# A change to a kernel

A Trainium2 kernel in raw Bass. Each change is traced through the code before it is run; then its result is given, and at the end why.

## The inputs

From the reference program:

~~~python
D_MODEL = 1024
BATCH = 1
SEQ = 256
DEPTH = 4
CHUNK = 64
N_MIXERS = 3
EPS = 1e-6
DSA_HEADS = 16
DSA_HEAD_DIM = D_MODEL // DSA_HEADS
IDX_HEADS = 8
IDX_DIM = 64
TOPK_MAX = 256
Q_BLOCK = CHUNK
DSA_IN = 3 * D_MODEL + IDX_HEADS * IDX_DIM + IDX_DIM + IDX_HEADS
NEG_INF = -1e30
RWKV_HEAD = 64
RWKV_HEADS = D_MODEL // RWKV_HEAD
LORA_DECAY = 64
LORA_A = 64
LORA_GATE = 128
GN_EPS = 64e-5
S5_GROUP = 16
S5_GROUPS = D_MODEL // S5_GROUP
S5_STATE = 64
DT_MIN = 1e-3
DT_MAX = 1e-1
D_FF = 2816
CONV_W = 3
N_A = (DEPTH + 2) // 3
N_B = (DEPTH + 1) // 3
N_C = DEPTH // 3
kernel_name = 'hybrid_dsa_rwkv7_s5_convffn'
~~~

The reference program's inputs, by name, type and shape:

~~~text
x: float32 [1, 256, 1024]
norm_mix: float32 [4, 1024]
norm_ffn: float32 [4, 1024]
dsa_w_in: float32 [2, 1024, 3656]
dsa_q_norm: float32 [2, 64]
dsa_k_norm: float32 [2, 64]
dsa_kidx_norm: float32 [2, 64]
dsa_w_out: float32 [2, 1024, 1024]
rwkv_mu: float32 [1, 6, 1024]
rwkv_w_rkv: float32 [1, 3, 1024, 1024]
rwkv_w0: float32 [1, 1024]
rwkv_w1: float32 [1, 1024, 64]
rwkv_w2: float32 [1, 64, 1024]
rwkv_a0: float32 [1, 1024]
rwkv_a1: float32 [1, 1024, 64]
rwkv_a2: float32 [1, 64, 1024]
rwkv_g1: float32 [1, 1024, 128]
rwkv_g2: float32 [1, 128, 1024]
rwkv_k_k: float32 [1, 1024]
rwkv_k_a: float32 [1, 1024]
rwkv_r_k: float32 [1, 16, 64]
rwkv_ln_g: float32 [1, 1024]
rwkv_ln_b: float32 [1, 1024]
rwkv_w_out: float32 [1, 1024, 1024]
s5_a_re: float32 [1, 64, 64]
s5_a_im: float32 [1, 64, 64]
s5_log_step: float32 [1, 64]
s5_b_re: float32 [1, 64, 64, 16]
s5_b_im: float32 [1, 64, 64, 16]
s5_c_re: float32 [1, 64, 16, 64]
s5_c_im: float32 [1, 64, 16, 64]
s5_d: float32 [1, 1024]
s5_w_glu: float32 [1, 1024, 2048]
s5_b_glu: float32 [1, 2048]
ffn_w_up: float32 [4, 1024, 5632]
ffn_conv_w: float32 [4, 3, 5632]
ffn_conv_b: float32 [4, 5632]
ffn_w_down: float32 [4, 2816, 1024]
~~~

## The kernel

This version passes the check below. Parts that the changes do not touch are left out, as marked.

~~~python
from contextlib import ExitStack
import numpy as np
import concourse.bass as bass
from concourse import mybir
ALU = mybir.AluOpType
ACT = mybir.ActivationFunctionType
AX_X = mybir.AxisListType.X
F32 = mybir.dt.float32
F32R = mybir.dt.float32r
P = 128
D = 1024
T = 256
# ... lines 13 to 23 left out
FC = F // P
# ... lines 25 to 30 left out
ROUND = 6
# ... lines 32 to 68 left out
        self.sem, self.n = sem, 0
# ... lines 70 to 73 left out
class Plan:
# ... lines 75 to 84 left out
    def weights(self, key, dmas=1, split=False):
        if split:
            self.split[key] = len(self.split_tiles)
            self.split_tiles.append(key)
            if key[1] != "v" and key[1:2] + key[3:] != ("down", 2):
# ... lines 90 to 98 left out
def make_plan(layers):
# ... lines 100 to 107 left out
    for L in layers:
# ... lines 109 to 128 left out
        simple([(L, "up", i) for i in range(2 * FC // 2)], split=True)
        for m in range(4):
            for g in range(3):
                plan.weights((L, "down", m, g), split=True)
            for b in range(2):
                plan.fill((L, "down", m, b), DOWN_BANKS[m] + b)
            for g in range(3):
                plan.used[(L, "down", m, g)] = (("down_part", L), 2 * m + g + 1) if g < 2 else \
                    ("bank_full", plan.bank[(L, "down", m, 1)])
    return plan
def trunk(nc, A, out, layers=(0, 1, 2, 3)):
    plan = make_plan(layers)
    ctx = ExitStack()
    with ctx:
        sems = {}
        def sem(*name):
            if name not in sems:
                sems[name] = ctx.enter_context(nc.semaphore("_".join(str(x) for x in name)))
            return sems[name]
# ... lines 148 to 183 left out
        def col(name, i=0, r=0):
            i += PAR[name][0]
            return par[:, i:i + 1] if isinstance(r, int) else par[:, bass.ds(r * ROUND + i, 1)]
        def bank_of(key):
            return banks[plan.bank[key][0]]
        def wait_full(eng, key, more=0):
            b, n = plan.bank[key]
            eng.wait_ge(sem("bank_full", b), more + n)
        per_layer = dict(tap2_done=2 * FC, tap1_done=2 * FC, taps_done=2 * FC, silu_done=FC // 2,
                         inner_ready=FC // 2, inner_rounded=FC // 2, gated_done=FC // 2, down_part=8, scaled=2,
# ... lines 194 to 197 left out
        mlp_names = ("tap2_done", "tap1_done", "taps_done", "silu_done", "inner_ready", "inner_rounded", "gated_done",
                     "down_part", "scaled")
        def since(name, L):
            if name not in per_layer:
                return 0
            earlier = [x for x in layers if x < L and (name in mlp_names or x % 3 == 0)]
            return per_layer[name] * len(earlier)
# ... lines 205 to 207 left out
        hT = slot_view(16, DC, T)
        sq = [slot_view(8, DC, T), slot_view(13, DC, T)]
        def updates(L, ffn=0):
            return 4 * (1 + 2 * layers.index(L) + ffn)
        freed = {}
        for L in layers:
            if L % 3 == 0:
                for i in range(4):
                    freed[(L, "q", i)] = (("q_raw", L), i + 1)
                    freed[(L, "k", i)] = (("k_raw", L), i + 1)
                    freed[(L, "v", i)] = (("v_ready", L), i + 1)
                for i in range(2):
                    freed[(L, "i", i)] = (("qi_ready", L), i + 1)
                freed[(L, "s", 0)] = (("ki_raw", L), 2)
            if L % 3 == 1:
                for i in range(4):
                    for n, s in enumerate("krv"):
                        freed[(L, s, i)] = (("rkv_ready", L), 4 * n + i + 1)
                    freed[(L, "w", i)] = (("wa_ready", L), 2 * i + 2)
                    freed[(L, "a", i)] = (("wa_ready", L), 8 + 2 * i + 2)
                    freed[(L, "g", i)] = (("g_ready", L), i + 1)
                freed[(L, "lora1", 0)] = (("lora_ready", L), 3)
            if L % 3 == 2:
                for m in range(4):
                    freed[(L, "glu", 2 * m)] = (("glu_ready", L), m + 1)
                    freed[(L, "glu", 2 * m + 1)] = (("glu_gate", L), 2 * m + 2)
            else:
                for m in range(4):
                    freed[(L, "o", m)] = (("x_ready",), updates(L) + m + 1)
            for j in range(FC // 2):
                freed[(L, "up", 2 * j)] = (("taps_done", L), 4 * j + 2)
                freed[(L, "up", 2 * j + 1)] = (("taps_done", L), 4 * j + 4)
            for m in range(4):
                for b in range(2):
                    freed[(L, "down", m, b)] = (("x_ready",), updates(L, 1) + m + 1)
        by_fill = {v: k for k, v in plan.bank.items()}
        def wait_free(pe, key):
            b, n = plan.bank[key]
            if n > 1:
                name, value = freed[by_fill[(b, n - 1)]]
                done, offset = signal(name)
                pe.wait_ge(done, value + offset)
        PER_ROUND = ROUND // NSLOT * 16
        def landed(eng, key, r=0):
            _, slot, count = plan.tile[key]
            eng.wait_ge(sem("weights_in", slot), r * PER_ROUND + count)
            return ring[:, slot, :].rearrange("p (k n) -> p k n", n=TILE)
        def wait_used(eng, key, r=0):
            name, at = plan.used[key]
            if name == "bank_full":
                eng.wait_ge(sem("bank_full", at[0]), r + at[1])
            else:
                done, offset = signal(name)
                eng.wait_ge(done, at + offset)
        def wait_half(eng, key, r=0):
            if key in plan.half:
                eng.wait_ge(sem("tile_half"), r * ROUND + plan.half[key])
            elif key[1] == "down":
                wait_full(eng, (key[0], "down", key[2], 0))
            else:
                wait_used(eng, key, r)
        def half_done(key, mm, last_of_first):
            if last_of_first and key in plan.half:
                mm.then_inc(sem("tile_half"), 1)
        def rows_of(key):
            return min(DC, FC - key[3] * DC) if key[1] == "down" else DC
        def split_part(key, b, w):
            n = plan.split[key] % NSPLIT
            k = rows_of(key)
            return w[:, 0:k, b * P:(b + 1) * P], w_high[n][:, b, 0:k, :], w_low[n][:, b, 0:k, :]
        def round_weights(act, key, *blocks, r=0):
            n = plan.split[key]
            w = landed(act, key, r)
            for b in blocks or range(2):
                if n >= NSPLIT:
                    (wait_used if b else wait_half)(act, plan.split_tiles[n - NSPLIT], r)
                raw, high, _ = split_part(key, b, w)
                act.activation(high, raw, ACT.Copy).then_inc(sem("w_rounded", b), 1)
        def rest_of_weights(eng, key, b, r=0):
            n = plan.split[key]
# ... lines 288 to 293 stand in the diff
            if n < len(plan.split_tiles) and (plan.split_tiles[n][0] == key[0] or plan.split_tiles[n][0] % 3 == 0):
                split(eng, plan.split_tiles[n], *block, r=r)
        def split_weights(pe, key, b, r=0):
            n = plan.split[key]
            pe.wait_ge(sem("w_split", b), r * ROUND + n + 1)
            return w_high[n % NSPLIT][:, b], w_low[n % NSPLIT][:, b]
        def product(pe, out_, lhs, rhs, start, stop):
            pe.matmul(out_, lhs[0], rhs[0], start=start, stop=False, skip_group_check=True)
            pe.matmul(out_, lhs[0], rhs[1], start=False, stop=False, skip_group_check=True)
            return pe.matmul(out_, lhs[1], rhs[0], start=False, stop=stop, skip_group_check=True)
        def norm_squares(act, n):
            for m in range(4):
                if m == (3 if n else 0):
                    act.activation(warm[:, n:n + 1], eps[:, 0:1], ACT.Sqrt)
                act.wait_ge(sem("x_ready"), 4 * n + m + 1)
                square_pair(act, n, m)
        def square_pair(act, n, m):
            act.activation(sq[n % 2][:, 2 * m:2 * m + 2, :], xT[:, 2 * m:2 * m + 2, :],
                           ACT.Square).then_inc(sem("squares"), 1)
        def gain_col(n, c):
            return col("norm_ffn" if n % 2 else "norm_mix", layers[n // 2] * DC + c)
        def round_early(act, n, m):
            if n and m == 3:
                act.activation(warm[:, n:n + 1], eps[:, 0:1], ACT.Sqrt)
            act.wait_ge(sem("x_ready"), 4 * n + m + 1)
            for c in (2 * m, 2 * m + 1):
                act.activation(early_parts[n % 2][0][:, c, :], xT[:, c, :], ACT.Identity,
                               scale=gain_col(n, c)).then_inc(sem("early_rounded"), 1)
            if n:
                square_pair(act, n, m)
        def split_early(dve, n, m):
            first = DC * h_splits(n)
            for c in (2 * m, 2 * m + 1):
                high, low = (x[:, c, :] for x in early_parts[n % 2])
                dve.wait_ge(sem("early_rounded"), first + c + 1)
                dve.scalar_tensor_tensor(out=low, in0=xT[:, c, :], scalar=gain_col(n, c), in1=high.bitcast(F32),
                                         op0=ALU.mult, op1=ALU.subtract).then_inc(sem("early_split"), 1)
        def add_squares(dve, n, m):
            if m == 0:
                return
            total = sq[n % 2][:, 0:2, :]
            dve.wait_ge(sem("squares"), 4 * n + m + 1)
            if m > 1:
                dve.wait_ge(sem("squares_added"), 3 * h_splits(n) + m - 1)
            dve.tensor_tensor(total, total, sq[n % 2][:, 2 * m:2 * m + 2, :], ALU.add).then_inc(sem("squares_added"), 1)
        def early_ready(pe, n, c):
            pe.wait_ge(sem("early_split"), DC * h_splits(n) + c + 1)
            if n and c == MEAN_AT:
                early_mean(pe, n)
        def early_mean(pe, n):
            pe.wait_ge(sem("squares_added"), 3 * (h_splits(n) + 1))
            for i in range(2):
                mm = pe.matmul(banks[7][:, 0:T], mean_all[:, :], sq[n % 2][:, i, :], start=i == 0, stop=i == 1)
            mm.then_inc(sem("mean_square"), 1)
        MEAN_AT = 4
        def norm_mean(pe, n):
            idle_turns(pe, 22)
            for c in range(DC):
                if c % 2 == 0:
                    pe.wait_ge(sem("squares"), 4 * n + c // 2 + 1)
                mm = pe.matmul(banks[7][:, 0:T], mean_all[:, :], sq[n % 2][:, c, :], start=c == 0, stop=c == DC - 1)
            mm.then_inc(sem("mean_square"), 1)
            idle_turns(pe, 30)
        def idle_turns(pe, n):
            for _ in range(n):
                pe.transpose(banks[6][:, 0:P], ident[:, :], ident[:, :])
        def norm_root(act, n):
            act.wait_ge(sem("mean_square"), n + 1)
            act.activation(rstd[:, :], banks[7][:, 0:T], ACT.Sqrt, bias=eps[:, 0:1]).then_inc(sem("root"), 1)
        def norm_scale(dve, n, gain, L, then=lambda c: None):
            dve.wait_ge(sem("root"), n + 1)
            dve.wait_ge(vector_step.sem, vector_step.mark(dve.reciprocal(rstd[:, :], rstd[:, :])))
            for c in range(DC + 1):
                if c < DC:
                    dve.scalar_tensor_tensor(out=hT[:, c, :], in0=xT[:, c, :], scalar=col(gain, L * DC + c),
                                             in1=rstd[:, :], op0=ALU.mult, op1=ALU.mult).then_inc(sem("h_ready"), 1)
                then(c)
                if c and splits_h(n):
                    dve.wait_ge(sem("h_rounded"), DC * h_splits(n) + c)
                    dve.tensor_tensor(x_low[:, c - 1, :], hT[:, c - 1, :], x_high[:, c - 1, :].bitcast(F32),
                                      ALU.subtract).then_inc(sem("h_split"), 1)
        def splits_h(n):
            return n % 2 == 1 or layers[n // 2] % 3 == 0
        def h_splits(n):
            return sum(splits_h(m) for m in range(n))
        def norm_round(act, n, key):
            for c in range(DC):
                wait_h(act, n, c)
                act.activation(x_high[:, c, :], hT[:, c, :], ACT.Copy).then_inc(sem("h_rounded"), 1)
                if c == 0:
                    ahead(round_weights, act, key)
        def norm_index(L, ffn):
            return 2 * layers.index(L) + ffn
        def wait_h(eng, n, c=DC - 1):
            eng.wait_ge(sem("h_ready"), DC * n + c + 1)
        def wait_split_h(pe, n, c=DC - 1):
            pe.wait_ge(sem("h_split"), DC * h_splits(n) + c + 1)
        def project(pe, key, x, ready=None, halfway=None):
            wait_free(pe, key)
            parts = {}
            for k, b in chunks_and_blocks(DC, ready):
                if ready and b == 0:
                    ready(k)
                if halfway and (k, b) == (0, 1):
                    halfway()
                if b not in parts:
                    parts[b] = split_weights(pe, key, b) if key in plan.split else landed(pe, key)
                out_, start, stop = bank_of(key)[:, b * T:(b + 1) * T], k == 0 and (b == 0 or not ready), k == DC - 1
                if key in plan.split:
                    mm = product(pe, out_, (parts[b][0][:, k, :], parts[b][1][:, k, :]), (x[0][:, k, :], x[1][:, k, :]),
                                 start, stop)
                    half_done(key, mm, b == 0 and k == DC - 1)
                else:
                    mm = pe.matmul(out_, parts[b][:, k, b * P:(b + 1) * P], x[:, k, :], start=start, stop=stop,
                                   skip_group_check=True)
            mm.then_inc(sem("bank_full", plan.bank[key][0]), 1)
        def chunks_and_blocks(n, as_ready):
            if as_ready:
                return [(k, b) for k in range(n) for b in range(2)]
            return [(k, b) for b in range(2) for k in range(n)]
        def project_tokens(pe, key, x, halfway):
            wait_free(pe, key)
            split_weights(pe, key, 0)
            split_weights(pe, key, 1)
            n = plan.split[key] % NSPLIT
            for b in range(TT):
                if b:
                    halfway()
                tok = slice(b * P, (b + 1) * P)
                for k in range(DC):
                    mm = product(pe, bank_of(key)[:, b * TILE:(b + 1) * TILE], (x[0][:, k, tok], x[1][:, k, tok]),
                                 (w_high[n][:, :, k, :], w_low[n][:, :, k, :]), k == 0, k == DC - 1)
            mm.then_inc(sem("bank_full", plan.bank[key][0]), 1)
        def add_residual(dve, L, s):
            for m in range(4):
                if m < 3:
                    ahead(rest_of_weights, dve, (L, s, m), 0)
                wait_full(dve, (L, s, m))
                pair = xT[:, 2 * m:2 * m + 2, :]
                dve.tensor_tensor(pair, pair, bank_of((L, s, m))[:, :].rearrange("p (a b) -> p a b", a=2),
                                  ALU.add).then_inc(sem("x_ready"), 1)
                dve.wait_ge(sem("x_ready"), updates(L) + m + 1)
                split_early(dve, norm_index(L, 1), m)
                add_squares(dve, norm_index(L, 1), m)
            ahead(rest_of_weights, dve, (L, s, 3), 0)
        def add_down(dve, L):
            for m in range(4):
# ... lines 441 to 446 stand in the diff
                    wait_full(dve, (L, "down", m, b))
                pair = xT[:, 2 * m:2 * m + 2, :]
                sums = psum[:, DOWN_BANKS[m]:DOWN_BANKS[m] + 2, :]
                if m < 3:
                    vector_step.mark(dve.tensor_tensor(pair, pair, sums[:, :, T:2 * T], ALU.add))
                    dve.wait_ge(vector_step.sem, vector_step.n)
                dve.tensor_tensor(pair, pair, sums[:, :, 0:T], ALU.add).then_inc(sem("x_ready"), 1)
                if before_dsa(L):
                    dve.wait_ge(sem("x_ready"), updates(L, 1) + m + 1)
                    split_early(dve, norm_index(L, 1) + 1, m)
                    add_squares(dve, norm_index(L, 1) + 1, m)
            ahead(rest_of_weights, dve, (L, "down", 3, 2), 0)
        def wait_slot(sp, key, r=0):
            n = plan.tile[key][0] - NSLOT
            if n >= 0:
                old = plan.tiles[n]
                if old in plan.split:
                    for b in range(2):
                        sp.wait_ge(sem("w_split", b), r * ROUND + plan.split[old] + 1)
                else:
                    wait_used(sp, old)
        def send(sp, key, pieces, r=0):
            slot = plan.tile[key][1]
            wait_slot(sp, key, r)
            dst = ring[:, slot, :].rearrange("p (k n) -> p k n", n=TILE)
            for place, src in pieces(dst):
                sp.dma_start(place, src).then_inc(sem("weights_in", slot), 16)
        def rows(w, c0, k0=0, kn=DC, cn=TILE):
            v = w.rearrange("(k p) n -> p k n", p=P)
            cols = slice(c0, c0 + cn) if isinstance(c0, int) else bass.ds(c0, cn)
            return v[:, k0:k0 + kn, cols]
        def send_plain(sp, key, w, c0):
            send(sp, key, lambda dst: [(dst, rows(w, c0))])
        def send_dsa(sp, L):
            w = A["dsa_w_in"][L // 3]
            for i in range(2):
                send_plain(sp, (L, "i", i), w, 3 * D + i * TILE)
            c = 3 * D + IDX_HEADS * HALF
            send(sp, (L, "s", 0), lambda dst: [(dst[:, :, 0:HALF], rows(w, c, cn=HALF)),
                                               (dst[:, :, HALF:P], rows(w, c, cn=HALF)),
                                               (dst[:, :, P:P + IDX_HEADS], rows(w, c + HALF, cn=IDX_HEADS))])
            for s in "kqv":
                for i in range(4):
                    send_plain(sp, (L, s, i), w, "qkv".index(s) * D + i * TILE)
            for i in range(4):
                send_plain(sp, (L, "o", i), A["dsa_w_out"][L // 3], i * TILE)
        UP_TILES = FC
        LOOPED = UP_TILES // ROUND - 1
        REST = ROUND * (LOOPED + 1)
        def send_mlp(sp, L):
            up, down = A["ffn_w_up"][L], A["ffn_w_down"][L]
            def up_tile(k, r=0):
                c0 = k % 2 * F + k // 2 * TILE
                send(sp, (L, "up", k), lambda dst: [(dst, rows(up, c0 + r * (ROUND // 2 * TILE)))], r)
            for k in range(ROUND):
                up_tile(k)
            with sp.Fori(0, LOOPED) as r:
                for k in range(ROUND, 2 * ROUND):
                    up_tile(k, r)
            for k in range(REST, UP_TILES):
                up_tile(k)
            for m in range(4):
                for g in range(3):
                    kn = rows_of((L, "down", m, g))
                    send(sp, (L, "down", m, g),
                         lambda dst: [(dst[:, 0:kn, :], rows(down, m * TILE, g * DC, kn))])
        conv = work[:, 9:11, :].rearrange("p a b -> p (a b)")[:, 0:3 * 1024].rearrange(
            "p (j h c t) -> p j h c t", j=3, h=2, c=2)
        gated = work[:, 10:12, :].rearrange("p a b -> p (a b)")[:, 1024:2560].rearrange(
            "p (j c t) -> p j c t", j=3, c=2)
        def over_up_tiles(eng, pair):
            for j in range(ROUND // 2):
                pair(j, 0)
            with eng.Fori(0, LOOPED) as r:
                for j in range(ROUND // 2, ROUND):
                    pair(j, r)
            for j in range(REST // 2, UP_TILES // 2):
                pair(j, 0)
        PJ = ROUND // 2
        def before_s5(L):
            return L + 1 in layers and (L + 1) % 3 == 2
        def before_dsa(L):
            return L + 1 in layers and (L + 1) % 3 == 0
        def mlp_pe(pe, L):
            n = norm_index(L, 1)
            early = early_parts[1]
            def pair(j, r):
                for h in range(2):
                    key = (L, "up", 2 * j + h)
                    if j >= PJ:
                        name, value = freed[(L, "up", 2 * j + h - ROUND)]
                        done, offset = signal(name)
                        pe.wait_ge(done, r * (4 * PJ) + (value + offset))
# ... lines 540 to 545 left out
                        if first and b == 0:
                            early_ready(pe, n, c) if j == 0 else wait_split_h(pe, n, c)
                        if b not in parts:
                            parts[b] = split_weights(pe, key, b, r)
                        mm = product(pe, banks[bank][:, b * T:(b + 1) * T], (parts[b][0][:, c, :], parts[b][1][:, c, :]),
                                     (high[:, c, :], low[:, c, :]), c == 0 and (b == 0 or not first), c == DC - 1)
                        half_done(key, mm, b == 0 and c == DC - 1)
                    mm.then_inc(sem("bank_full", bank), 1)
                if before_s5(L) and j == UP_TILES // 2 - 2:
                    s5_turn_a(pe)
                if before_s5(L) and j == UP_TILES // 2 - 1:
                    s5_turn_c(pe)
            over_up_tiles(pe, pair)
            for m in range(4):
                for g in range(3):
                    if m == 0:
                        pe.wait_ge(sem("inner_ready"), min(4 * (g + 1), FC // 2) + since("inner_ready", L))
                    kn = rows_of((L, "down", m, g))
                    for b in range(2):
                        key = (L, "down", m, b)
                        bank = plan.bank[key][0]
                        if g == 0:
                            wait_free(pe, key)
                        high, low = split_weights(pe, (L, "down", m, g), b)
                        for k in range(kn):
                            c = g * DC + k
                            first, last = g == 0 and k == 0, g == 2 and k == kn - 1
                            if m < 3:
                                pe.matmul(banks[bank][:, :], high[:, k, :], inner[:, :, c, :], start=first, stop=False,
                                          skip_group_check=True)
                                mm = pe.matmul(banks[bank][:, 0:T], low[:, k, :], inner_high[:, c, :], start=False,
                                               stop=last, skip_group_check=True)
                            else:
                                mm = product(pe, banks[bank][:, 0:T], (high[:, k, :], low[:, k, :]),
                                             (inner_high[:, c, :], inner_low[:, c, :]), first, last)
                        half_done((L, "down", m, g), mm, b == 0)
                        if g == 2:
                            mm.then_inc(sem("bank_full", bank), 1)
                    if g < 2:
                        mm.then_inc(sem("down_part"), 1)
        def mlp_act(act, L):
            def round_inner(j, r):
                act.wait_ge(sem("gated_done"), r * PJ + (j + 1 + since("gated_done", L)))
                act.activation(inner_high[:, at(2 * j, r), :], gated[:, j % 3], ACT.Copy).then_inc(sem("inner_rounded"), 1)
            def pair(j, r):
                if j == 0:
                    ahead(round_weights, act, (L, "up", 1))
                for h in range(2):
                    key = (L, "up", 2 * j + h)
                    if j:
                        ahead(round_weights, act, key, 0, r=r)
                        wait_full(act, key, r)
                    else:
                        act.wait_ge(sem("scaled"), h + 1 + since("scaled", L))
                    for b in range(2):
                        c = h * FC + 2 * j + b
                        act.activation(conv[:, j % 3, h, b, :], bank_of(key)[:, b * T:(b + 1) * T], ACT.Identity,
                                       bias=col("ffn_conv_b", c + L * 2 * FC, r),
                                       scale=col("ffn_conv_w", c + (L * 3 + 2) * 2 * FC, r)).then_inc(sem("tap2_done"), 1)
                    if j:
                        ahead(round_weights, act, key, 1, r=r)
                act.wait_ge(sem("taps_done"), r * (4 * PJ) + (4 * j + 2 + since("taps_done", L)))
                act.activation(conv[:, j % 3, 0], conv[:, j % 3, 0], ACT.Silu).then_inc(sem("silu_done"), 1)
                if j:
                    round_inner(j - 1, r)
            over_up_tiles(act, pair)
            round_inner(UP_TILES // 2 - 1, 0)
            for m in range(4):
                for g in range(3):
                    if (m, g) != (3, 2):
                        ahead(round_weights, act, (L, "down", m, g))
                    if before_s5(L):
                        s5_exponentials(act, 3 * m + g)
                if before_dsa(L):
                    round_early(act, norm_index(L, 1) + 1, m)
            ahead(round_weights, act, (L, "down", 3, 2))
        def at(c, r, n=2):
            return slice(c, c + n) if isinstance(r, int) else bass.ds(r * ROUND + c, n)
        def mlp_pool(pool, L):
            def rest_of_inner(j, r):
# ... lines 626 to 634 stand in the diff
                    s5_load(pool, L + 1, j)
            over_up_tiles(pool, pair)
# ... lines 637 to 643 stand in the diff
            dve.tensor_tensor(pair if out_ is None else out_, pair, rstd[:, :].unsqueeze(1).to_broadcast([P, 2, T]),
                              ALU.mult).then_inc(done, 1)
        def mlp_dve(dve, L):
            def pair(j, r):
                if before_s5(L) and j == UP_TILES // 2 - 1:
                    dve.wait_ge(sem("params_turned"), 1)
                    dve.tensor_copy(small(A_RE, 2), banks[6][:, 0:2 * S5_H]).then_inc(sem("a_ready"), 1)
                if j == 0:
                    for h in range(2):
                        scale_bank(dve, (L, "up", h), sem("scaled"))
                    ahead(rest_of_weights, dve, (L, "up", 1), 0)
                for h in range(2):
                    if j:
                        ahead(rest_of_weights, dve, (L, "up", 2 * j + h), 0, r=r)
                    bank = bank_of((L, "up", 2 * j + h))
                    for tap in (1, 0):
                        for b in range(2):
                            c = h * FC + 2 * j + b
                            lag = 2 - tap
                            if tap == 1:
                                dve.wait_ge(sem("tap2_done"), r * (4 * PJ) + (4 * j + 2 * h + 2 + since("tap2_done", L)))
                                done = sem("tap1_done")
                            else:
                                dve.wait_ge(sem("tap1_done"), r * (4 * PJ) + (4 * j + 2 * h + b + 1 + since("tap1_done", L)))
                                done = sem("taps_done")
                            row = conv[:, j % 3, h, b, lag:T]
                            dve.scalar_tensor_tensor(
# ... lines 671 to 682 stand in the diff
        v_tok = slot_view(2, TT, D)
        qiT = work[:, 3, 0:1024].rearrange("p (c t) -> p c t", t=T)
        kiT = work[:, 3, 1024:1280]
        ki_sq = work[:, 3, 1280:1536]
        ki_rs = work[:, 3, 1536:1792]
        rs_k = work[:, 12, :].rearrange("p (b n) -> p b n", b=4)
        qk_sq = work[:, 4, 0:1024].rearrange("p (b n) -> p b n", b=2)
        relu = [work[:, 4, 1024:2048].rearrange("p (h k) -> p h k", h=IDX_HEADS),
                work[:, 5, :].rearrange("p (h k) -> p h k", h=IDX_HEADS)]
        score = [work[:, 6, 0:128], work[:, 6, 256:512]]
        bias = [work[:, 6, 512:640], work[:, 6, 768:1024]]
        top8 = work[:, 6, 1024:1032]
        w_idx = work[:, 6, 1040:1056]
        row_max = work[:, 6, 1056:1088]
        neg_max = work[:, 6, 1088:1120]
        row_sum = work[:, 6, 1120:1152]
        recip = work[:, 6, 1152:1184]
        q_scale = work[:, 6, 1184:1216]
        qk_gain = work[:, 6, 1216:1217]
        att = work[:, 16, :].rearrange("p (b n) -> p b n", b=2)
        prob = work[:, 11, :].rearrange("p (b n) -> p b n", b=2)
        x_parts = (x_high, x_low)
        HG = 4
        GROUPS = DSA_HEADS // HG
        UNIT = [(0, 0), (0, 1), (1, 0), (1, 1), (0, 2), (0, 3), (1, 2), (1, 3)]
        NU = len(UNIT)
        VALUE_BANK = (6, 7, 2, 3)
        def unit(u):
            qt, g = UNIT[u]
            return qt, g, qt + 1
        def before(u):
            return sum(unit(x)[2] for x in range(u))
        def probT(u):
            qt, g, _ = unit(u)
            at = g % 2 * 1024
            return work[:, 13 + g // 2, at:at + 1024] if qt else work[:, 9, g * 512:(g + 1) * 512]
        def q_cols(u):
            qt, g, _ = unit(u)
            at = (g * TT + qt) * HG
            return slice(at, at + HG)
        def unit_cols4(u):
            return slice(u * HG, (u + 1) * HG)
        def order(i):
            return 2 * (i % 2) + i // 2
        IDX_ORDER = [0, 2, 4, 6, 1, 3, 5, 7]
        LOGITS = ((0, 4, 2, 0), (1, 2, 4, 0), (1, 2, 2, 2))
        def heads(x, h):
            return x[HALF * (h % 2):HALF * (h % 2) + HALF, h // 2, :]
        def dsa_pe(pe, L):
            n = norm_index(L, 0)
            def logits(part):
                qt, per, first, skip = LOGITS[part]
                kw = (qt + 1) * P
                if part == 0:
                    pe.wait_ge(sem("ki_ready"), 1 + since("ki_ready", L))
                    pe.wait_ge(sem("qi_ready"), 2 + since("qi_ready", L))
                if part == 2:
                    pe.wait_ge(sem("relu_done"), 2 + since("relu_done", L))
                for i in range(per):
                    for odd in range(2):
                        h = IDX_ORDER[skip + i + 4 * odd]
                        mm = pe.matmul(banks[first + odd][:, i * kw:(i + 1) * kw],
                                       heads(qiT, h)[:, qt * P:(qt + 1) * P],
                                       kiT[HALF * odd:HALF * odd + HALF, 0:kw], start=True, stop=True)
                mm.then_inc(sem("logits"), 1)
            def k_mean(i):
                pe.wait_ge(sem("k_raw"), i + 1 + since("k_raw", L))
                if i >= 2:
                    pe.wait_ge(sem("k_root"), i - 1 + since("k_root", L))
                pe.matmul(banks[6 + i % 2][:, :], mean_head[:, :], qk_sq[:, i % 2, :], start=True,
                          stop=True).then_inc(sem("k_mean"), 1)
            def q_sum(g):
                pe.wait_ge(sem("q_raw"), g + 1 + since("q_raw", L))
                if g == 0:
                    pe.wait_ge(sem("k_root"), 4 + since("k_root", L))
                if g == 2:
                    pe.wait_ge(sem("q_root"), 1 + since("q_root", L))
                sq_ = qk_sq[:, g % 2, :].rearrange("p (c t) -> p c t", c=2)
                for qt in range(TT):
                    at = (g * TT + qt) * HG
# ... lines 763 to 864 left out
        def dsa_act(act, L):
# ... lines 866 to 869 left out
            def evict_k(i):
                key = (L, "k", i)
                ahead(round_weights, act, key, 0)
                wait_full(act, key)
                ahead(round_weights, act, key, 1)
# ... lines 875 to 879 left out
            def evict_q(g):
                key = (L, "q", g)
                ahead(round_weights, act, key, 0)
                wait_full(act, key)
                ahead(round_weights, act, key, 1)
# ... lines 885 to 895 left out
            def evict_v(i):
                key = (L, "v", i)
                ahead(round_weights, act, key, 0)
                wait_full(act, key)
                ahead(round_weights, act, key, 1)
# ... lines 901 to 925 left out
            ahead(round_weights, act, (L, "i", 1))
# ... lines 927 to 976 left out
        def round_out(act, L):
            for m in range(4):
                if m < 3:
                    ahead(round_weights, act, (L, "o", m))
                round_early(act, norm_index(L, 1), m)
            ahead(round_weights, act, (L, "o", 3))
        def dsa_dve(dve, L):
# ... lines 984 to 1036 left out
            def split(s, i):
                ahead(rest_of_weights, dve, (L, s, i), 0)
# ... lines 1039 to 1092 left out
        def dsa_pool(pool, L):
            def split(s, i):
                ahead(rest_of_weights, pool, (L, s, i), 1)
# ... lines 1096 to 1423 left out
        def rwkv_act(act, L):
# ... lines 1425 to 1540 left out
            for q in range(4):
                pair = slice(2 * q, 2 * q + 2)
                act.wait_ge(sem("gated"), q + 1)
                act.activation(x_high[:, pair, :], y_gated[:, pair, :], ACT.Copy).then_inc(sem("y_rounded"), 1)
            round_out(act, L)
        def rwkv_pool(pool, L):
# ... lines 1547 to 1565 left out
            for i in range(NSPLIT):
                for b in range(2):
                    rest_of_weights(pool, (L, "o", i), b)
            for m in range(4):
                ahead(rest_of_weights, pool, (L, "o", m), 1)
        def rwkv_dve(dve, L):
# ... lines 1572 to 1729 left out
            def normalised(q):
# ... lines 1731 to 1735 left out
                dve.tensor_tensor(y_gated[:, pair, :], y_gated[:, pair, :], bonus[:, pair, :], ALU.add).then_inc(sem("gated"), 1)
# ... lines 1737 to 1747 left out
            dve.wait_ge(sem("w_split", 0), plan.split[(L, "o", 1)] + 1)
# ... lines 1749 to 1810 left out
        def s5_pool(pool, L):
# ... lines 1812 to 1818 left out
            for i in range(NSPLIT):
                if i == 1:
                    pool.wait_ge(sem("x_state"), 4)
                rest_of_weights(pool, (L, "glu", i), 1)
            for i in range(8):
                ahead(rest_of_weights, pool, (L, "glu", i), 1)
# ... lines 1825 to 1843 left out
        def s5_act(act, L):
# ... lines 1845 to 1891 left out
            for m in range(4):
                ahead(round_weights, act, (L, "glu", 2 * m))
# ... lines 1894 to 1898 left out
                if m < 3:
                    ahead(round_weights, act, (L, "glu", 2 * m + 1))
                round_early(act, norm_index(L, 1), m)
            ahead(round_weights, act, (L, "glu", 7))
# ... lines 1903 to 2117 left out
        def s5_dve(dve, L):
# ... lines 2119 to 2200 left out
            for i in range(NSPLIT):
                rest_of_weights(dve, (L, "glu", i), 0)
# ... lines 2203 to 2215 left out
            for m in range(4):
                ahead(rest_of_weights, dve, (L, "glu", 2 * m), 0)
# ... lines 2218 to 2232 left out
                if m < 3:
                    ahead(rest_of_weights, dve, (L, "glu", 2 * m + 1), 0)
# ... lines 2235 to 2237 left out
            ahead(rest_of_weights, dve, (L, "glu", 7), 0)
        x_tok = slot_view(0, TT, D)
        par_rows = slot_view(1, PAR_BLOCKS, P)
        def start_splits(split, eng, i, *block):
            key = plan.tiles[i]
            if key[0] % 3 == 0:
                split(eng, key, *block)
# ... lines 2245 to 2350 left out
        def load_dve(dve):
# ... lines 2352 to 2357 left out
            start_splits(rest_of_weights, dve, 0, 0)
# ... lines 2359 to 2388 left out
        def start_dve(dve):
            start_splits(rest_of_weights, dve, 0, 1)
            for m in range(4):
                split_early(dve, 0, m)
            start_splits(rest_of_weights, dve, 1, 0)
        def queries(dve, L):
            def then(c):
                if c == 3:
                    ahead(rest_of_weights, dve, (L, "i", 0), 0)
# ... lines 2398 to 2402 left out
        def second_pair(dve, L):
            def then(c):
                if c == 2:
                    ahead(rest_of_weights, dve, (L, "up", 0), 0)
# ... lines 2407 to 2416 left out
        def _(pool):
# ... lines 2418 to 2421 left out
            pool.wait_ge(sem("w_split", 1), 1)
            start_splits(rest_of_weights, pool, 1, 1)
# ... lines 2424 to 2429 left out
        def _(act):
# ... lines 2431 to 2433 left out
            for L in layers:
# ... lines 2435 to 2444 left out
                norm_round(act, norm_index(L, 1), (L, "up", 0))
# ... lines 2446 to 2489 left out
~~~

## The check

Each version is built for the chip and then run in the instruction-level simulator with its race detector on. The run must end, and the outputs must be finite and agree with the reference within bounds. A version can fail by a data race, a semaphore race, a deadlock, NaN or inf, wrong values, a read of memory that it has not written, or a refusal by the build. The simulator fills memory that was never written with NaN and refuses most reads of bytes that still belong to an earlier tile.

## Change 1, to the kernel above

~~~diff
--- before.py
+++ after.py
@@ -288,6 +288,8 @@
             w = ring[:, plan.tile[key][1], :].rearrange("p (k n) -> p k n", n=TILE)
             raw, high, low = split_part(key, b, w)
             eng.wait_ge(sem("w_rounded", b), r * ROUND + n + 1)
+            if b and n:
+                eng.wait_ge(sem("w_split", b), r * ROUND + n)
             eng.tensor_tensor(low, raw, high.bitcast(F32), ALU.subtract).then_inc(sem("w_split", b), 1)
         def ahead(split, eng, key, *block, r=0):
             n = plan.split[key] + NSPLIT
@@ -441,6 +443,8 @@
                 for g in range(3):
                     if (m, g) != (3, 2):
                         ahead(rest_of_weights, dve, (L, "down", m, g), 0)
+                        if not before_s5(L):
+                            ahead(rest_of_weights, dve, (L, "down", m, g), 1)
                     if before_s5(L) and 3 * m + g < LAST_PART:
                         s5_tables(dve, 3 * m + g)
                 for b in range(2):
@@ -626,9 +630,18 @@
                 pool.wait_ge(sem("inner_rounded"), r * PJ + (j + 1 + since("inner_rounded", L)))
                 pool.tensor_tensor(inner_low[:, at(2 * j, r), :], gated[:, j % 3],
                                    inner_high[:, at(2 * j, r), :].bitcast(F32), ALU.subtract).then_inc(sem("inner_ready"), 1)
+            def gate(j, r):
+                pool.wait_ge(sem("silu_done"), r * PJ + (j + 1 + since("silu_done", L)))
+                pool.wait_ge(sem("taps_done"), r * (4 * PJ) + (4 * j + 4 + since("taps_done", L)))
+                if j >= 3:
+                    pool.wait_ge(sem("inner_ready"), r * PJ + (j - 2 + since("inner_ready", L)))
+                pool.tensor_tensor(gated[:, j % 3], conv[:, j % 3, 0], conv[:, j % 3, 1],
+                                   ALU.mult).then_inc(sem("gated_done"), 1)
             def pair(j, r):
-                for h in range(2):
-                    ahead(rest_of_weights, pool, (L, "up", 2 * j + h), 1, r=r)
+                if j == 0:
+                    for h in range(2):
+                        ahead(rest_of_weights, pool, (L, "up", h), 1, r=r)
+                gate(j, r)
                 if j:
                     rest_of_inner(j - 1, r)
                 if before_s5(L) and j < PJ:
@@ -637,7 +650,8 @@
             rest_of_inner(UP_TILES // 2 - 1, 0)
             for m in range(4):
                 for g in range(3):
-                    ahead(rest_of_weights, pool, (L, "down", m, g), 1)
+                    if before_s5(L) or (m, g) == (3, 2):
+                        ahead(rest_of_weights, pool, (L, "down", m, g), 1)
         def scale_bank(dve, key, done, out_=None):
             wait_full(dve, key)
             pair = bank_of(key)[:, :].rearrange("p (a b) -> p a b", a=2)
@@ -671,12 +685,8 @@
                                 out=row, in0=bank[:, b * T:(b + 1) * T - lag],
                                 scalar=col("ffn_conv_w", c + (L * 3 + tap) * 2 * FC, r),
                                 in1=row, op0=ALU.mult, op1=ALU.add).then_inc(done, 1)
-                dve.wait_ge(sem("silu_done"), r * PJ + (j + 1 + since("silu_done", L)))
-                dve.wait_ge(sem("taps_done"), r * (4 * PJ) + (4 * j + 4 + since("taps_done", L)))
-                if j >= 3:
-                    dve.wait_ge(sem("inner_ready"), r * PJ + (j - 2 + since("inner_ready", L)))
-                dve.tensor_tensor(gated[:, j % 3], conv[:, j % 3, 0], conv[:, j % 3, 1],
-                                  ALU.mult).then_inc(sem("gated_done"), 1)
+                    if j:
+                        ahead(rest_of_weights, dve, (L, "up", 2 * j + h), 1, r=r)
             over_up_tiles(dve, pair)
             add_down(dve, L)
         qT, kT = slot_view(0, DC, T), slot_view(1, DC, T)
~~~

### Trace

1. Hunks in order.
 - `rest_of_weights`: for `b` = 1 and `n` > 0, a wait `w_split[1] >= r*ROUND + n` before the subtract into `w_low`.
 - `add_down`: DVE takes the block-1 splits `ahead (L,"down",m,g)`, except for (3,2), when `not before_s5(L)`.
 - `mlp_pool`: new `gate(j, r)` writes `gated[:, j%3]`, reads `conv[:, j%3, 0/1]`, waits on `silu_done`, `taps_done`, `inner_ready`, and increments `gated_done`. Block-1 up splits remain only at j = 0.
 - pool down loop: block 1 stays on Pool only for `before_s5(L)` or (3,2).
 - `mlp_dve`: the gate multiply and its three waits go; a block-1 split after each h's taps for j >= 1 comes in.

2. Sizes. FC = 2816/128 = 22, so `UP_TILES` = 22, pairs j = 0..10; `ROUND` = 6, `PJ` = 3, `LOOPED` = 2, `REST` = 18. Pairs 0..2 are plain, 3..5 loop with r = 0, 1 (real pairs 3..8), and 9, 10 are plain. The `NSPLIT` line is left out; `ahead` of "o" 2 and 3 must feed "up" 0 and 1, with `for i in range(NSPLIT)` starting "o", which fits 2. That value is used below.

3. Coverage of block 1. Pool at j = 0 splits up2 and up3 (`ahead` of up0, up1). DVE at pair j splits tiles 2j+2 and 2j+3: pair 1 gives up4, up5; real pair 8 (j = 5, r = 1) gives up18, up19; pair 9 gives up20, up21; pair 10 gives down(0,0), down(0,1). Then `add_down` gives down(0,2) from (0,0) through the tile after down(3,2) from (3,1), and Pool does the second tile after from (3,2). With `before_s5` (L = 1) Pool takes all twelve. Each tile is split once, none missed. Across layers, `ahead` refuses a next layer that is not a multiple of 3, alike for both engines.

4. Can increments of `w_split[1]` from DVE and Pool get out of order, so that PE's `wait_ge(w_split[b], r*ROUND+n+1)` is met by the wrong tile? The new wait makes tile n's subtract start only after the count is n. For pair 1, DVE splitting up4 (index s+4, s the index of up0) needs count s+4, that is, up3 from Pool complete. In the loop, tile 8 at r = 1 needs 6 + s + 8 = s+14, which is tile 13 complete, while tile 14 is the one being split. Handing back: Pool's down(0,2) in layer 1 waits for down(0,1), split by DVE; Pool's (3,2) waits for DVE's (3,1). The next user in layers 1 and 2 (`rest_of_weights(pool, (L,"o",i), b)`, glu) waits too. The chain is total, so this closes. Block 0 keeps its split of labour in the MLP on DVE, untouched.

5. Could the guard wait for itself? Tile n's predecessor is issued earlier on the same queue or on the other queue in ascending order. At start, DVE splits tile 0 block 1 (n = 0, no guard) and Pool tile 1 after `pool.wait_ge(sem("w_split", 1), 1)`; the guard value is the same 1. No cycle.

6. Does DVE's in-order queue deadlock on block 1? Pair j, h = 0: DVE waits for `w_rounded[0]` of tile 2j+2, does the taps of tile 2j, then waits for `w_rounded[1]` of tile 2j+2. ACT issues that rounding by `if j: ahead(round_weights, act, key, 1)` right after the tap2 activations of tile 2j; its `wait_used` names tile 2j, already full by `wait_full(act, key, r)`. It needs nothing later from DVE. At h = 1, ACT's block 0 rounding waits for half of tile 2j+1; for the full tile PE needs its `w_split[1]`, issued by DVE at the end of pair j-1, or by Pool in pair 0 for up3. Pool's up3 waits on ACT's pair-0 `ahead(round_weights, act, (L,"up",1))`, the first statement there. No circle.

7. Down phase. DVE's b = 1 split of down(0,2) waits for ACT's block 1 rounding, which waits for `down_part` 1 from PE on down(0,0). PE needs both splits of down(0,0), done in pair 10, and `inner_ready` 4, from ACT and Pool. For m, DVE's last split is (m+1,1), rounded after `bank_full` of down m; PE's down m needs only tiles to (m,2), split already at g = 0. Only then does DVE add. Before DSA, ACT's `round_early(m)` waits for `x_ready` of m after issuing the same three roundings DVE consumes first, so the two queues agree. For m = 3, (3,1) is before `round_early` on ACT too, and (3,2) comes after it on ACT while DVE and Pool do it last. Closes.

8. Overwrites of `w_low`/`w_high`. DVE writes `w_low[n%2]` block 1, read by PE for tile n-2. The chain is PE use, ACT `wait_used`, `w_rounded[1]`, DVE. The ring tile is refilled only after `sp.wait_ge(sem("w_split", b), ...)` for both b, and the count now proves completion from either engine.

9. `gate` inputs. `conv[:, j%3, 0]` after Silu: `silu_done >= j+1`. `conv[:, j%3, 1]` from DVE: four taps-0 increments per pair, so 4j+4 covers h = 0, 1 and b = 0, 1. In the loop r adds 3 and 12. Both are complete on every trip.

10. Overwriting `conv[j%3]`, now read by Pool at pair j-3: ACT's tap2 of pair j follows, in its own queue, `round_inner(j-2)`, which waited `gated_done >= j-1`, so gate(j-2) and thus gate(j-3) are done. DVE's taps wait for `tap2_done`. Pair 3: round_inner(1) in pair 2 needed count 2, gate(0) included. For the next layer, `round_inner(10)` waited for count 11.

11. Overwriting `gated[j%3]`: gate(j) waits `inner_ready >= j-2`, which is rest_of_inner(j-3), issued in Pool's pair j-2, before this wait, so Pool does not wait on its own future. That increment followed `inner_rounded`, so ACT's read is done as well. rest_of_inner(j-1) reads Pool's own output; the Trainium skill's GPSIMD page warns about consecutive Pool instructions across cores, but here `inner_rounded` follows ACT's `gated_done` wait, a completion chain. Final pair: gate(10) then rest(9), rest(10); ACT's round_inner(9) needs gate(9) only. No cycle.

12. Legality and space. Both inputs and the output are SBUF: conv covers columns 0..3071 of slots 9-10, gated 1024..2559 of slots 10-11, that is 3072..4607 from slot 9, so they do not overlap. Shapes are [P,2,256] each, as before. GpSimd touches no PSUM.

13. Lost DVE waits. DVE no longer waits on `silu_done` or runs the last gate before `add_down`. Could `s5_tables` or `split_early` overwrite conv early? The first act of `add_down` is block 0 of down(0,2), which waits for ACT's rounding, issued after `round_inner(10)` waited for gate(10). ACT is strict FIFO by the Trainium skill's PSUM page, so the Pool reads are over. The pair-10 copy into `small(A_RE, 2)` lies in a left-out layout; conv and gated held live pairs at that moment before too, with ACT's round_inner(9) not ordered ahead of it. First writes of gated in a layer now come from Pool: `taps_done` and `silu_done` carry DVE's and ACT's earlier uses of slots 10 and 11.

14. Weighing. The riskiest new access is Pool's read of `conv` against ACT's rewrite three pairs later, closed by `act.wait_ge(sem("gated_done"), ...)` in `round_inner`. The riskiest semaphore is `w_split[1]` shared by two engines, closed by the added guard. What remains is hidden S5 code that might lean on the removed waits. The forecast is a pass.

Verdict before the run: it passes the check (chance of passing: 87 in 100).

### Result

The version passed the check. It also gave the right result on a Trainium2 chip.

## Why change 1 passed

A near version failed with a semaphore race:

~~~text
SemaphoreRace: DVE (I-16310) increments semaphore 108:w_split_1 from 22 to 23 and is not ordered after SP (I-19415)'s wait for it >= 22, which can be met by Pool (I-915) (incremented it to 22) and also by this update: on hardware the wait may pass after either.
~~~

From that version to this one:

~~~diff
--- before.py
+++ after.py
@@ -289,4 +289,6 @@
             raw, high, low = split_part(key, b, w)
             eng.wait_ge(sem("w_rounded", b), r * ROUND + n + 1)
+            if b and n:
+                eng.wait_ge(sem("w_split", b), r * ROUND + n)
             eng.tensor_tensor(low, raw, high.bitcast(F32), ALU.subtract).then_inc(sem("w_split", b), 1)
         def ahead(split, eng, key, *block, r=0):
~~~

The change most easily breaks on `w_split[1]`. In the MLP its block-1 increments used to come from Pool alone; now DVE adds most of them, and consumers still wait for plain counts.

`w_rounded[1]` does not order the two producers. ACT rounds tile n after tile n-2 has been used (taking `NSPLIT` as 2), and that says nothing about Pool's subtract of tile n-1.

The added `eng.wait_ge(sem("w_split", b), r * ROUND + n)` makes each block-1 subtract start only after the previous one has completed. Count n+1 can then mean tile n only.

Without these two lines the near version raised a SemaphoreRace. DVE's step from 22 to 23 was not ordered after SP's wait for 22, the wait in `wait_slot` that lets a ring slot be refilled. The tiles are likely up3 on Pool and up4 on DVE, in layer 0. If DVE finished first, its increment could supply the count meant for Pool's tile, and SP could refill a slot that Pool still reads.

The message states the rule: a wait must not be satisfiable by different unordered increments. The gate moved to Pool holds through `gated_done`, `inner_rounded` and `inner_ready`. The version also gave the right result on the chip.

The trace in hindsight. Step 4 decided it: the recount holds, since up tile 8 at r = 1 waits for s+14, which is tile 13 complete. Step 8 adds the SP consumer that the near version's message names. Steps 10 and 11 close the moved gate: `round_inner(j-2)` waits for j-1 in `gated_done`, and `gate(j)` waits for j-2 in `inner_ready`. Steps 2 to 4 and 6 to 8 rest on `NSPLIT` being 2, whose line is left out. Step 13 leans on the unprinted S5 layout and on unprinted earlier users of slots 10 and 11; the pass shows no fault there in the simulator, and the chip result was right in what was run.

To carry over. When part of a counted semaphore's increments moves to a second engine, check at every handover that each increment is ordered after the increments before it, or after the waits that do not count it, because waits on the inputs (here `w_rounded`) need not order the two producers.
